# A change to a kernel

A Trainium2 kernel in raw Bass. Each change is traced through the code before it is run; then its result is given, and at the end why.

## The inputs

From the reference program:

~~~python
D_MODEL = 2048
BATCH = 1
SEQ = 256
DEPTH = 1
D_FF = 5632
A_HEADS = 8
A_HEAD_DIM = 128
Q_LORA = 512
KV_LORA = 256
IDX_HEADS = 16
IDX_DIM = 128
TOPK_MAX = 256
Q_BLOCK = 128
B_HEADS = 8
B_HEAD_DIM = 128
CONV_WIDTH = 4
CHUNK = 64
B_WIDTH = B_HEADS * B_HEAD_DIM
D_MIX = A_HEADS * A_HEAD_DIM + B_WIDTH
IN_SPLITS = (Q_LORA, KV_LORA, IDX_DIM, IDX_HEADS, B_WIDTH, B_WIDTH, B_WIDTH, B_WIDTH, B_HEADS, B_HEADS)
D_IN = sum(IN_SPLITS)
DEEPNORM_ALPHA = (2.0 * DEPTH) ** 0.25
DEEPNORM_BETA = (8.0 * DEPTH) ** -0.25
EPS = 1e-6
kernel_name = 'hybrid_dsa_gdn_macaron_block'
~~~

The reference program's inputs, by name, type and shape:

~~~text
x: float32 [1, 256, 2048]
ffn1_w_gate: float32 [1, 2048, 5632]
ffn1_w_up: float32 [1, 2048, 5632]
ffn1_w_down: float32 [1, 5632, 2048]
ln1_g: float32 [1, 2048]
ln1_b: float32 [1, 2048]
w_in: float32 [1, 2048, 5024]
q_norm_g: float32 [1, 512]
kv_norm_g: float32 [1, 256]
w_uq: float32 [1, 512, 8, 128]
w_uk: float32 [1, 8, 128, 256]
w_uv: float32 [1, 8, 256, 128]
w_q_idx: float32 [1, 512, 2048]
k_idx_ln_g: float32 [1, 128]
k_idx_ln_b: float32 [1, 128]
conv_w: float32 [1, 4, 3072]
a_log: float32 [1, 8]
dt_bias: float32 [1, 8]
o_norm_g: float32 [1, 128]
w_out: float32 [1, 2048, 2048]
ln2_g: float32 [1, 2048]
ln2_b: float32 [1, 2048]
ffn2_w_gate: float32 [1, 2048, 5632]
ffn2_w_up: float32 [1, 2048, 5632]
ffn2_w_down: float32 [1, 5632, 2048]
ln3_g: float32 [1, 2048]
ln3_b: float32 [1, 2048]
~~~

## The kernel

This version passes the check below. Parts that the changes do not touch are left out, as marked.

~~~python
from contextlib import ExitStack
import concourse.bass as bass
from concourse import mybir
ALU = mybir.AluOpType
ACT = mybir.ActivationFunctionType
F32 = mybir.dt.float32
F32R = mybir.dt.float32r
I32 = mybir.dt.int32
AX_X = mybir.AxisListType.X
P = 128
BANK = 512
EPS = 1e-6
ALPHA = 2.0 ** 0.25
UNIT_KT = 2
RAW_SLOTS = 8
SPLIT_SLOTS = 3
# ... lines 17 to 21 left out
KB = 1024
# ... lines 23 to 26 left out
def ring_place(u, units, slots):
    if slots != SPLIT_SLOTS:
        return u % slots
    back = {0: 0, 1: 2, 2: 1}[units % slots]
    middle = max(1, units // 2)
    steps_back = min(max(u - middle, 0), back)
    return (u - 2 * steps_back) % slots
class Stream:
# ... lines 35 to 48 left out
    def index(self, p, it, u):
        return it * self.phases[p].units + (self.base[p] + u)
# ... lines 51 to 55 left out
        earlier = sum(ring_place(v, n, RAW_SLOTS) == s for v in range(u))
        return it * (16 * self.uses(self.phases[p], s)) + 16 * (self.loads[p][s] + earlier + 1)
    def freed(self, p, it, u, slots):
# ... lines 59 to 66 left out
        else:
            prev = [v for v in range(n) if ring_place(v, n, slots) == s]
            c = prev[-1] - n + 1 if prev else -n
            if not over:
                if p > 0:
                    m = self.phases[p - 1].units
                    prev = [v for v in range(m) if ring_place(v, m, slots) == s]
                    before = prev[-1] - m + 1 if prev else -m
                    c = max(c, before) if self.phases[p].iters > 1 else before
                elif isinstance(it, int) and it == 0:
                    return None
        return it * n + (self.base[p] + c)
def hybrid_block(nc, x, x_t, ffn1_w_gate, ffn1_w_up, ffn1_w_down, ln1_g, ln1_b, w_in, q_norm_g, kv_norm_g,
# ... lines 80 to 83 left out
    KT = D // P
# ... lines 85 to 94 left out
    TAPS = conv_w.shape[1]
    S = T * P
# ... lines 97 to 106 left out
    KU = KT // UNIT_KT
    DOWN_U = FT // UNIT_KT
# ... lines 109 to 111 left out
    F1GU, F1D, WA, WZ, WB, WC, WQI, WUQ, WO, F2GU, F2D = range(11)
    QI_CHUNKS, UQ_CHUNKS, QU = IH * ID // BANK, AH * AD // BANK, QT // UNIT_KT
    st = Stream([
        Phase("ffn1 gate and up", GATE_CHUNKS, 2 * KU, BANK),
        Phase("ffn1 down", OUT_CHUNKS, DOWN_U, BANK),
        Phase("w_in: latents and index key", 1, A_ITERS * KU, A_W),
# ... lines 118 to 120 left out
        Phase("w_q_idx", 1, QI_CHUNKS * QU, BANK),
        Phase("w_uq", 1, UQ_CHUNKS * QU, BANK),
        Phase("w_out", OUT_CHUNKS, KU, BANK),
        Phase("ffn2 gate and up", GATE_CHUNKS, 2 * KU, BANK),
# ... lines 125 to 131 stand in the diff
        def at(name, offset, shape, dt=F32):
            return nc.alloc_sbuf_tensor_at(name, shape, dt, offset=offset)
        def mz(name, kb, shape, dt=F32):
            return at(name, MZ + int(kb * KB), shape, dt)
        raw = at("raw", base, [P, RAW_SLOTS, UNIT_KT, BANK])
        whi = at("whi", base + 32 * KB, [P, SPLIT_SLOTS, UNIT_KT, BANK], F32R)
        wlo = at("wlo", base + 44 * KB, [P, SPLIT_SLOTS, UNIT_KT, BANK], F32R)
        xT = at("xT", base + 56 * KB, [P, KT, 2, S], F32R)
        resid = at("resid", base + 88 * KB, [P, T, D])
        hT = mz("hT", 0, [P, FT, 2, S], F32R)
        edge = mz("edge", 16, [P, EDGES, 2, UNIT_KT, BANK], F32R)
# ... lines 143 to 146 left out
        qkvT = mz("qkvT", 0, [P, CONV_TILES, S])
        zab = mz("zab", 24, [P, T, Z_COLS])
        lat = mz("lat", 90.5, [P, T, A_COLS])
        xs = mz("xs", 40, [P, 4, S + TAPS - 1])
# ... lines 151 to 157 left out
        th = mz("th", 66.5, [P, 4, S])
# ... lines 159 to 162 left out
        cqT = mz("cqT", 90.5, [P, QT, 2, S], F32R)
        ckv = mz("ckv", 58.5, [P, T, KR])
        ckvT = mz("ckvT", 60.5, [P, RT, S])
        kidxT = mz("kidxT", 62.5, [P, S])
# ... lines 167 to 181 left out
        qidxT = at("qidxT", base + 56 * KB, [P, IH, S])
        qT = at("qT", base + 72 * KB, [P, AH, S])
        wuk = at("wuk", base + 80 * KB, [P, RT, AH, AD])
        sel = mz("sel", 12, [P, T, S])
        ndist_i = mz("ndist_i", 12, [P, T, S], I32)
# ... lines 187 to 228 left out
        acc0 = psum("acc0", [P, 2, BANK])
        acc1 = psum("acc1", [P, 2, BANK])
# ... lines 231 to 238 left out
        sem = Sems()
        raw_loaded = [sem(f"raw_loaded{i}") for i in range(RAW_SLOTS)]
        hi_done, lo_done, unit_used = sem("hi_done"), sem("lo_done"), sem("unit_used")
        acc0a_done = sem("acc0a_done")
        acc0_free = [sem("acc0a_free"), sem("acc0b_free")]
        acc1_free = [sem("acc1a_free"), sem("acc1b_free")]
# ... lines 245 to 247 left out
        def load_unit(sp, p, it, u, src):
            s = ring_place(u, st.phases[p].units, RAW_SLOTS)
            free = st.freed(p, it, u, RAW_SLOTS)
            if free is not None:
                wait(sp, lo_done, free)
# ... lines 253 to 275 left out
        def split_hi(act, p, it, u):
# ... lines 277 to 279 left out
            act.wait_ge(raw_loaded[r], st.loaded(p, it, u))
            if free is not None:
                wait(act, unit_used, free)
            act.activation(hi[:, s, :, 0:w], raw[:, r, :, 0:w], ACT.Copy).then_inc(hi_done, 1)
        def split_lo(dve, p, it, u):
# ... lines 285 to 287 left out
            dve.wait_ge(hi_done, st.index(p, it, u + 1))
            dve.tensor_tensor(lo[:, s, :, 0:w], raw[:, r, :, 0:w], hi[:, s, :, 0:w].bitcast(F32),
                              ALU.subtract).then_inc(lo_done, 1)
        def token_mm(pe, p, it, u, acc, half, stat, kt0, first, last):
# ... lines 292 to 294 left out
            for k in range(UNIT_KT):
                kt = kt0 + k
# ... lines 297 to 302 left out
        def unit_mm(pe, p, it, u, acc, free, n_chunk, moving, stat, kt0, first, last, a_done=None):
            n = st.phases[p].units
            s = ring_place(u, n, SPLIT_SLOTS)
            pe.wait_ge(lo_done, st.index(p, it, u + 1))
            for half in range(2):
                if first and n_chunk is not None:
                    wait(pe, free[half], n_chunk)
                if moving == "w":
                    ins = token_mm(pe, p, it, u, acc, half, stat, kt0, first, last)
                else:
                    for c in range(2):
                        cols = slice((2 * half + c) * P, (2 * half + c) * P + P)
                        o = acc[:, half, c * S:c * S + S]
                        for k in range(UNIT_KT):
                            hi, lo = stat[:, kt0 + k, 0, :], stat[:, kt0 + k, 1, :]
                            end = last and k == UNIT_KT - 1
                            pe.matmul(o, whi[:, s, k, cols], hi, start=first and k == 0 and c == 0,
                                      stop=False, skip_group_check=True)
                            pe.matmul(o, whi[:, s, k, cols], lo, start=False, stop=False,
                                      skip_group_check=True)
                            ins = pe.matmul(o, wlo[:, s, k, cols], hi, start=False, stop=end,
                                            skip_group_check=True)
                if half == 0 and last and a_done is not None:
                    ins.then_inc(a_done, 1)
            ins.then_inc(unit_used, 1)
        def exit_units(pe, p, stat, by_tile, entry):
            n, it = st.phases[p].units, st.phases[p].iters - 1
            for half in range(2):
                for u in range(n - by_tile, n):
                    if half == 0:
                        pe.wait_ge(lo_done, st.index(p, it, u + 1))
# ... lines 334 to 336 left out
                    if half == 1:
                        ins.then_inc(unit_used, 1)
                if half == 0:
                    ins.then_inc(acc0a_done, 1)
        def halves(bank):
            return bank.rearrange("p (k s) -> p k s", k=2)
# ... lines 343 to 358 left out
        def tile_to_xT_pe(pe, e, q, t):
# ... lines 360 to 363 left out
            pe.wait_ge(sem("ln_out"), 2 * OUT_CHUNKS * (e - 1) + NORM_ORDER.index((q, t)) + 1)
# ... lines 365 to 368 left out
        def tile_to_xT_act(act, e, q, t):
            act.wait_ge(sem("xT_ps"), quarter_of(e, q, t))
            act.activation(xT[:, 4 * q:4 * q + 4, 0, t * P:t * P + P],
                           quarter_bank(q, t).rearrange("p (k s) -> p k s", k=4), ACT.Copy).then_inc(sem("xT_hi"), 1)
# ... lines 373 to 379 left out
        def entry_units(pe, e, p):
            def half_unit(v, half):
                c, k = ENTRY[v]
                pe.wait_ge(lo_done, st.index(p, 0, v + 1))
                pe.wait_ge(sem("xT_lo"), 4 + quarter_of(e, k // 2, half))
                if k == 0:
                    pe.wait_ge((acc0_free, acc1_free)[c][half], (n0, n1)[c][p])
                ins = token_mm(pe, p, 0, v, (acc0, acc1)[c], half, xT, 2 * k, k == 0, k == KU - 1)
                if half == 1:
                    ins.then_inc(unit_used, 1)
                elif c == 0 and k == KU - 1:
                    ins.then_inc(acc0a_done, 1)
# ... lines 392 to 455 left out
        def first_hi(act, kt, landed, done):
            act.wait_ge(landed, 16)
            act.activation(xT[:, kt, 0, :], x_raw[:, kt, :], ACT.Copy).then_inc(done, 1)
        def to_xT_act(act, q):
            if q == 0:
                first_hi(act, slice(0, UNIT_KT), sem("x_first"), sem("xT_hi_first"))
                split_first_hi(act)
                split_hi(act, F1GU, 0, 1)
                first_hi(act, slice(UNIT_KT, 4), sem("x_loaded0"), sem("xT_hi"))
                return
            first_hi(act, slice(4 * q, 4 * q + 4), sem(f"x_loaded{q}"), sem("xT_hi"))
# ... lines 467 to 474 left out
        def to_xT_dve(dve, q):
            if q == 0:
                first_lo(dve, slice(0, UNIT_KT), sem("xT_hi_first"), 1, sem("xT_lo_first"))
                split_first_lo(dve)
                split_lo(dve, F1GU, 0, 1)
                first_lo(dve, slice(UNIT_KT, 4), sem("xT_hi"), 1, sem("xT_lo"))
                return
            first_lo(dve, slice(4 * q, 4 * q + 4), sem("xT_hi"), q + 1, sem("xT_lo"))
# ... lines 483 to 494 left out
        def norm_columns(dve, e, t, cols, done):
            dve.wait_ge(sem("ln_rstd"), T * e + t + 1)
            dve.wait_ge(sem("ln_gains"), 32 * (e + 1))
            dve.scalar_tensor_tensor(out=resid[:, t, cols], in0=resid[:, t, cols], scalar=mv[:, t, 0:1],
                                     in1=ln_g[:, cols], op0=ALU.subtract, op1=ALU.mult).then_inc(sem("ln_mid"), 1)
            dve.wait_ge(sem("ln_mid"), done)
            dve.scalar_tensor_tensor(out=resid[:, t, cols], in0=resid[:, t, cols], scalar=rstd[:, t:t + 1],
                                     in1=ln_b[:, cols], op0=ALU.mult, op1=ALU.add).then_inc(sem("ln_out"), 1)
# ... lines 503 to 539 left out
        def split_first_hi(act):
            for k, (landed, done) in enumerate(((sem("raw_first"), sem("first_split")), (raw_loaded[0], hi_done))):
                act.wait_ge(landed, 16)
                act.activation(whi[:, 0, k, :], raw[:, 0, k, :], ACT.Copy).then_inc(done, 1)
# ... lines 544 to 548 left out
        def first_unit_mm(pe):
            for k in range(UNIT_KT):
                pe.wait_ge((sem("first_split"), lo_done)[k], 2 - k)
# ... lines 552 to 558 left out
            ins.then_inc(unit_used, 1)
# ... lines 560 to 582 left out
        def hT_pe(pe, f, c):
            for half in range(2):
                pe.wait_ge(acc1_free[half], c + n1[GU[f]])
# ... lines 586 to 590 left out
        def hT_act(act, f, c):
            act.wait_ge(sem("hT_ps"), c + f * GATE_CHUNKS)
            act.activation(hT[:, bass.ds(4 * (c - 1), 4), 0, :], tp_pair(0), ACT.Copy).then_inc(sem("hT_hi"), 1)
# ... lines 594 to 598 left out
        def gate_times_up(dve, f, c):
            dve.wait_ge(unit_used, st.index(GU[f], c, 0))
            for t in range(T):
                dve.wait_ge(acc0_free[t], c + n0[GU[f]])
                dve.tensor_tensor(gated[:, t], gated[:, t], acc1[:, t], ALU.mult).then_inc(acc1_free[t], 1)
# ... lines 604 to 638 left out
        def ffn_act(act, f, last):
            def gate_up(c, prev):
# ... lines 641 to 643 left out
                for u in range(LEAD if prev or f == 0 else ENTRY_SPLITS, 2 * KU + LEAD):
# ... lines 645 to 649 left out
                    if u == gate_read:
                        act.wait_ge(unit_used, st.index(GU[f], c, gate_read - 1))
                        if prev or f > 0:
                            act.wait_ge(sem("hT_ps"), c + f * GATE_CHUNKS)
                        act.activation(gated[:], acc0[:], ACT.Tanh, scale=0.5).then_inc(sem("tanh_gate"), 1)
# ... lines 655 to 666 left out
        def resid_add(dve, p, c, scale, in_phase, t):
            cols = bass.ds(c * BANK, BANK)
            if t == 0:
                dve.wait_ge(acc0a_done, c + (n0[p] + 1))
            else:
                dve.wait_ge(unit_used, st.index(p, c, in_phase))
            dve.scalar_tensor_tensor(out=resid[:, t, cols], in0=acc0[:, t], scalar=scale,
                                     in1=resid[:, t, cols], op0=ALU.mult, op1=ALU.add)\
               .then_inc(acc0_free[t], 1)
        def resid_stats(dve, p, c, t):
            dve.wait_ge(acc0_free[t], c + (n0[p] + 1))
# ... lines 678 to 692 left out
        def ffn_dve(dve, f, last):
            def gate_up(c, prev):
# ... lines 695 to 699 left out
                for u in range(LEAD if prev or f == 0 else ENTRY_SPLITS, 2 * KU + LEAD):
# ... lines 701 to 705 left out
                    if u == gate_read:
                        dve.wait_ge(sem("tanh_gate"), c + (f * GATE_CHUNKS + 1))
                        for t in range(T):
                            dve.scalar_tensor_tensor(out=gated[:, t], in0=gated[:, t], scalar=1.0, in1=acc0[:, t],
                                                     op0=ALU.add, op1=ALU.mult).then_inc(acc0_free[t], 1)
# ... lines 711 to 806 left out
        def mixer_pool(pool):
            pool.wait_ge(unit_used, st.index(WA, 0, 0))
# ... lines 809 to 813 left out
            pool.wait_ge(unit_used, st.index(WZ, 0, 0))
            pool.memset(xs[:, :, 0:TAPS - 1], 0.0).then_inc(sem("xs_th_free"), 1)
            pool.wait_ge(sem("lat_ss"), 2 * T)
            pool.wait_ge(sem("k_mv"), T)
            pool.tensor_scalar(rs[:, 0], ss[:, 0], 1.0 / QR, EPS, ALU.mult, ALU.add).then_inc(sem("lat_rs"), 1)
            pool.tensor_scalar(rs[:, 1], ss[:, 1], 1.0 / KR, EPS, ALU.mult, ALU.add).then_inc(sem("lat_rs"), 1)
            pool.tensor_scalar(rs[:, 2], kmv[:, :, 1], EPS, None, ALU.add).then_inc(sem("lat_rs"), 1)
# ... lines 821 to 872 left out
            for lvl in range(1, LEVELS + 1):
# ... lines 874 to 884 left out
                if lvl == 1:
                    pool.wait_ge(unit_used, st.index(WQI, 0, 0))
# ... lines 887 to 891 left out
            pool.iota(ndist_i[:], pattern=[[-P, T], [1, S]], base=0, channel_multiplier=-1).then_inc(sem("ndist"), 1)
# ... lines 893 to 908 left out
            for t in range(T):
                ro = sm("ro")[:, t]
                pool.wait_ge(sem("o_ms"), t + 1)
                pool.tensor_scalar(ro, sm("sso")[:, t], EPS, None, ALU.add).then_inc(sem("o_r"), 1)
# ... lines 913 to 915 left out
            pool.wait_ge(unit_used, st.index(WO, 2, 0))
# ... lines 917 to 920 left out
        def score_bank(i):
            return halves(tp[:, (i + 2) % 4])
        def kT_bank(pair):
            return halves((acc0, acc1)[pair // 2][:, pair % 2])
        def att_first(h):
            return acc0[:, h // 4, (h % 4) * P:(h % 4) * P + P]
        def att_second(h):
            return halves(tp[:, h // 2])[:, h % 2, :]
        def o_bank(h):
            return (acc0[:, 0], acc0[:, 1], tp[:, 2], tp[:, 3])[h % 4][:, 0:S]
        def all_heads(acc):
            return acc[:].rearrange("p b (h c) -> p (b h) c", h=4)
        def yT_banks(q):
            return (acc1[:], tp[:, 0:2])[q].rearrange("p b (k s) -> p (b k) s", k=2)
        def z_of(t):
            return zab[:, t, 0:BW].rearrange("p (h d) -> p h d", d=BD)
        def mixer_act(act):
            def read_tile(p, c, units, dst, t, col0=0):
                if t == 0:
                    act.wait_ge(acc0a_done, c + (n0[p] + 1))
                else:
                    act.wait_ge(unit_used, st.index(p, c, units))
                w = st.phases[p].width
                act.activation(dst[:, t, bass.ds(c * w + col0, w)], acc0[:, t, 0:w], ACT.Copy)\
                   .then_inc(acc0_free[t], 1)
            def read_latents(c, t):
                act.wait_ge(unit_used, st.index(WA, 0, (KU + 4, 2 * KU)[c]))
                act.activation(lat[:, t, c * A_W:c * A_W + A_W], (acc0, acc1)[c][:, t, 0:A_W], ACT.Copy)\
                   .then_inc((acc0_free, acc1_free)[c][t], 1)
# ... lines 950 to 953 left out
            entry_splits_act(act, 1, WA)
            for u in range(ENTRY_SPLITS, 2 * KU + LEAD):
                split_hi(act, WA, 0, u)
                if u in (13, 14):
                    read_latents(0, u - 13)
# ... lines 959 to 965 stand in the diff
                               accum_out=ss[:, 1, t:t + 1]).then_inc(sem("lat_ss"), 1)
            for u in range(LEAD, KU):
                split_hi(act, WZ, 0, u)
                if u in (2, 3):
                    read_latents(1, u - 2)
                if u in (4, 5):
                    latent_squares(u - 4)
# ... lines 973 to 998 stand in the diff
                qkv_chunk(c, True)
            act.wait_ge(sem("lat_norm"), 3 * T)
            def square_group(g):
# ... lines 1002 to 1004 left out
                if g < 4:
                    act.activation(group(ktok, *GROUPS[g]), heads4(token_bank(g)), ACT.Copy).then_inc(sem("ktok"), 1)
            for c in range(C_ITERS):
                for u in range(LEAD, KU + LEAD):
                    i = c * KU + u
                    split_hi(act, WC, c, u)
                    if i == 2:
                        act.wait_ge(sem("lat_ps"), 1)
                        act.activation(cqT[:, :, 0, :], tp_pair(0), ACT.Copy).then_inc(sem("cqT_hi"), 1)
                    if i == 3:
                        act.activation(ckvT[:], halves(tp[:, 2]), ACT.Copy).then_inc(sem("latT"), 1)
                        act.activation(kidxT[:], tp[:, 3, 0:S], ACT.Copy).then_inc(sem("latT"), 1)
# ... lines 1017 to 1032 left out
                    if 13 <= i < 17:
                        n = i - 13
                        act.wait_ge(sem("v_ps"), n + 1)
                        act.activation(group(vb, *GROUPS[n]), heads4(v_bank(n)), ACT.Copy).then_inc(sem("vtok"), 1)
# ... lines 1037 to 1040 left out
                    if 17 <= i < 21:
# ... lines 1042 to 1044 left out
                        act.activation(kbT[:, n % 2], heads4(kbT_bank(n)), ACT.Copy).then_inc(sem("kbT"), 1)
                    if u >= KU:
                        read_tile(WC, c, KU, zab, u - KU)
            def x_first(t):
                act.wait_ge(sem("x0_ps"), t + 1)
                act.activation(xinv[:, t], heads8(x_bank(t)), ACT.Copy).then_inc(sem("x0"), 1)
            x_first(0)
            for w in range(LATENT_UNITS):
# ... lines 1053 to 1055 left out
                if u % QU == QU - 1:
                    j, dst = u // QU, (qidxT if p == WQI else qT)
                    for half in range(2):
                        if half == 0:
                            act.wait_ge(acc0a_done, n0[p] + j + 1)
                        else:
                            act.wait_ge(unit_used, st.index(p, 0, u + 1))
                        act.activation(dst[:, 4 * j + 2 * half:4 * j + 2 * half + 2, :], halves(acc0[:, half]),
                                       ACT.Copy).then_inc(acc0_free[half], 1)
                if w == 0:
                    x_first(1)
                for m in items_behind(w):
                    lvl, kind, t = item(m)
                    if kind == 0:
                        act.wait_ge(sem("t1_ps"), T * (lvl - 1) + t + 1)
                        rows = slice(0, P) if lvl <= LEVELS else LOWER
                        act.activation(t1[rows, t], heads8(x_bank(t)[rows]), ACT.Copy).then_inc(sem("t1"), 1)
                    if kind == 2:
                        act.wait_ge(sem("x_ps"), T * (lvl - 1) + t + 1)
                        rows = slice(0, P) if lvl < LEVELS else UPPER
                        act.activation(xinv[rows, t], heads8(x_bank(t)[rows]), ACT.Copy).then_inc(sem("x_up"), 1)
                if w % 2:
                    split_hi(act, p, 0, u + LEAD)
                if 1 <= w < 5:
                    t, cols = (w - 1) // 2, slice(BANK * ((w - 1) % 2), BANK * ((w - 1) % 2) + BANK)
                    act.wait_ge(acc0_free[t], n0[WQI])
                    wait(act, sem("z"), w - 2)
                    act.activation(thz[:, w % 2], zab[:, t, cols], ACT.Tanh, scale=0.5).then_inc(sem("thz"), 1)
# ... lines 1084 to 1089 left out
            for pair in range(AH // 2):
                act.wait_ge(sem("kT_ps"), pair + 1)
                act.activation(kT[:, 2 * pair:2 * pair + 2, :], kT_bank(pair), ACT.Copy).then_inc(sem("kT"), 1)
# ... lines 1093 to 1104 left out
            def values(t):
                act.wait_ge(sem("vatt_ps"), t + 1)
                act.activation(vatt[:, t], all_heads((acc1, acc0)[t]), ACT.Copy).then_inc(sem("vatt"), 1)
# ... lines 1108 to 1113 left out
            for b in range(2):
                four("state", b + 1, b, state, acc1)
            act.wait_ge(sem("o0_ps"), 1)
            act.activation(o_first[:], all_heads(acc0), ACT.Copy).then_inc(sem("o_out"), 1)
            exps(2)
            for b in range(2):
                four("vnew1", b + 1, b, vnew1, acc1)
# ... lines 1121 to 1123 left out
            act.activation(pT0[:, :, 0:P], tp[:, 0:2].rearrange("p b (h q) -> p (b h) q", h=4), ACT.Copy)\
               .then_inc(sem("pT_part0"), 1)
            act.wait_ge(sem("oq_ps"), 1)
            act.activation(o_state[:], all_heads(acc0), ACT.Copy).then_inc(sem("o_out"), 1)
            def second_keys(i):
                act.wait_ge(sem("pT_ps"), i + 1)
                act.activation(pT1[:, SOFTMAX[i][1]], heads4(pT_bank(i, 1)), ACT.Copy).then_inc(sem(f"pT_part{i}"), 1)
            second_keys(1)
            act.wait_ge(sem("o1_ps"), 1)
            act.activation(o_second[:], all_heads(acc1), ACT.Copy).then_inc(sem("o_out"), 1)
            second_keys(2)
            def oT_hi(h):
                act.wait_ge(sem("oT_ps"), h + 1)
                act.activation(xT[:, h, 0, :], o_bank(h), ACT.Copy).then_inc(sem("oT_hi"), 1)
# ... lines 1138 to 1142 left out
            for q in range(2):
                split_hi(act, WO, 0, 3 + q)
                act.wait_ge(sem("yT_ps"), q + 1)
                act.activation(xT[:, AH + 4 * q:AH + 4 * q + 4, 0, :], yT_banks(q), ACT.Copy)\
# ... lines 1147 to 1152 left out
            for u in range(LEAD, KU + SPLIT_SLOTS):
                split_hi(act, WO, OUT_CHUNKS - 1, u)
        def gate_exps(act):
            act.wait_ge(sem("gate_in"), 2)
# ... lines 1157 to 1163 left out
        def mixer_dve(dve):
            entry_splits_dve(dve, 1, WA)
            for u in range(ENTRY_SPLITS, 2 * KU + LEAD):
                split_lo(dve, WA, 0, u)
            key = slice(QR + KR, QR + KR + ID)
# ... lines 1169 to 1175 stand in the diff
                    dve.wait_ge(sem("k_stats"), t + 1)
                    dve.bn_aggr(kmv[:, t], kstats[:, t]).then_inc(sem("k_mv"), 1)
                dve.tensor_scalar(widx[:], lat[:, :, QR + KR + ID:A_COLS], W_SCALE, None, ALU.mult)\
                   .then_inc(sem("widx"), 1)
            def latent_norms(t):
# ... lines 1181 to 1189 left out
                dve.scalar_tensor_tensor(out=lat[:, t, key], in0=lat[:, t, key], scalar=rs[:, 2, t:t + 1],
                                         in1=ki_b[:], op0=ALU.mult, op1=ALU.add).then_inc(sem("lat_norm"), 1)
            for u in range(LEAD, KU + LEAD):
                split_lo(dve, WZ, 0, u)
                if u == 4:
# ... lines 1195 to 1201 stand in the diff
                        dst = qkvT[:, bass.ds(4 * c + j, 1), :].rearrange("p a s -> p (a s)")
                        w = cw[:, tap, bass.ds(4 * c + j, 1)]
                        if step == 0:
                            dve.tensor_scalar(dst, xs[:, j, tap:tap + S], w, None, ALU.mult)\
                               .then_inc(sem("conv_sum"), 1)
                        else:
# ... lines 1208 to 1213 stand in the diff
                                         in1=qkvT[:, bass.ds(4 * c, 4), :], op0=ALU.add, op1=ALU.mult)\
                   .then_inc(sem("xs_th_free"), 1)
            def gate_inputs():
                for t in range(T):
                    dve.wait_ge(acc0_free[t], n0[WB])
                dve.wait_ge(sem("delta_gains"), 48)
                dve.tensor_tensor(sm("xa"), zab[:, :, BW:BW + BH], dtb[:].unsqueeze(1).to_broadcast([P, T, BH]),
                                  ALU.add).then_inc(sem("gate_in"), 1)
                dve.wait_ge(sem("gate_in"), 1)
                dve.scalar_tensor_tensor(out=sm("ax"), in0=sm("xa"), scalar=-1.0, in1=sm("xa"), op0=ALU.mult,
                                         op1=ALU.max).then_inc(sem("gate_in"), 1)
# ... lines 1225 to 1232 stand in the diff
                dve.tensor_scalar(sm("beta"), sm("tb"), 0.5, 0.5, ALU.mult, ALU.add).then_inc(sem("beta"), 1)
# ... lines 1234 to 1242 stand in the diff
                    if u in (5, 6) and not prev:
# ... lines 1244 to 1249 stand in the diff
                qkv_chunk(c, True)
            def sum_group(g):
                i, t, hh = SQ_ORDER[g]
                dve.wait_ge(sem("qk_sq"), g + 1)
                dve.reduce_sum(sm(("rq", "rk")[i])[:, t, G8 * hh:G8 * hh + G8], heads4(sqs[:, g % 2]), AX_X)\
                   .then_inc(sem("qk_ss"), 1)
            def decay_differences(n):
# ... lines 1257 to 1259 left out
                for k in range(G8):
                    h = G8 * hh + k
                    dve.scalar_tensor_tensor(out=dT[:, t, h], in0=sum_bank(n)[:, k * P:k * P + P],
                                             scalar=sm("lk")[:, t, h:h + 1], in1=not_ahead[:],
                                             op0=ALU.subtract, op1=ALU.add).then_inc(sem("dT_diff"), 1)
# ... lines 1265 to 1275 left out
            def kk_times_decay(n):
# ... lines 1277 to 1279 left out
                for rows, cols in ((UPPER, slice(0, P)), (LOWER, LOWER)):
                    heads = slice(G8 * hh, G8 * hh + G8)
                    dve.tensor_tensor(aT[rows, t, heads, 0:cols.stop - cols.start], heads4(v_bank(n))[rows, :, cols],
                                      dT[rows, t, heads, cols], ALU.mult).then_inc(sem("kk_m"), 1)
# ... lines 1284 to 1286 left out
                dve.wait_ge(sem("dT"), n + 1)
                dve.tensor_tensor(group(aiT, t, hh), heads4(sum_bank(n)), group(dT, t, hh), ALU.mult)\
                   .then_inc(sem("qk_m"), 1)
            def y_first(t):
# ... lines 1291 to 1298 stand in the diff
            for c in range(C_ITERS):
                for u in range(LEAD, KU + LEAD):
                    i = c * KU + u
                    split_lo(dve, WC, c, u)
                    if i == 2:
                        conv(B_ITERS - 1, 1, range(0, 2))
                    if i == 3:
                        conv(B_ITERS - 1, 1, range(2, TAPS))
# ... lines 1307 to 1316 left out
                    if i == 12:
                        dve.wait_ge(sem("qk_ss"), SQ_GROUPS)
                        dve.tensor_scalar(two("rq"), two("rq"), 4 * EPS, None, ALU.add).then_inc(sem("qk_r"), 1)
# ... lines 1320 to 1323 left out
                    if i == 14:
                        factors()
                        dve.wait_ge(sem("gc"), 1)
                        dve.scalar_tensor_tensor(out=sm("lk"), in0=sm("lk"), scalar=0.5, in1=sm("gc"), op0=ALU.mult,
                                                 op1=ALU.add).then_inc(sem("gc"), 1)
# ... lines 1329 to 1338 left out
            for w in range(LATENT_UNITS):
# ... lines 1340 to 1344 left out
                for m in items_behind(w):
                    lvl, kind, t = item(m)
                    if kind == 1:
# ... lines 1348 to 1351 left out
                        elif lvl == LEVELS:
# ... lines 1353 to 1360 left out
                if 2 <= w < 10:
                    i = (w - 2) % 4
                    t, cols = i // 2, slice(BANK * (i % 2), BANK * (i % 2) + BANK)
                    if w < 6:
                        dve.wait_ge(sem("thz"), i + 1)
                        dve.scalar_tensor_tensor(out=zab[:, t, cols], in0=thz[:, (i + 1) % 2], scalar=1.0,
                                                 in1=zab[:, t, cols], op0=ALU.add, op1=ALU.mult)\
                           .then_inc(sem("z"), 1)
                    else:
                        dve.wait_ge(sem("z"), i + 1)
                        zt = zab[:, t, cols].rearrange("p (h d) -> p h d", d=BD)
# ... lines 1372 to 1374 left out
            for pair in range(SCORE_ITEMS // T):
                for hh in range(2):
                    for t in range(T):
# ... lines 1378 to 1382 left out
                        else:
                            dve.wait_ge(sem("score_acc"), T * (h - 1) + t + 1)
                            dve.scalar_tensor_tensor(out=dst, in0=src, scalar=w, in1=dst, op0=ALU.mult, op1=ALU.add)\
# ... lines 1386 to 1409 left out
            def logits(t, heads):
                n = (t + 1) * P
                for h in heads:
                    dve.wait_ge(sem("att_ps"), AH // 2 + h // 4 + 1 if t == 0 else h // 2 + 1)
                    slope = 2.0 ** (-8.0 * (h + 1.0) / AH)
                    dve.scalar_tensor_tensor(out=(prob0, prob1)[t][:, h, :], in0=ndist[:, t, 0:n],
                                             scalar=slope / A_SCALE, in1=(att_first, att_second)[t](h)[:, 0:n],
                                             op0=ALU.mult, op1=ALU.add).then_inc(sem("att_z"), 1)
            def select(i):
                t, heads = SOFTMAX[i]
                n, m = (t + 1) * P, heads.stop - heads.start
                prob = (prob0, prob1)[t][:, heads]
# ... lines 1422 to 1431 stand in the diff
                t, heads = SOFTMAX[i]
                n, m = (t + 1) * P, heads.stop - heads.start
                prob = (prob0, prob1)[t][:, heads]
                dve.wait_ge(sem("prob_exp"), EXPS[i])
# ... lines 1436 to 1446 left out
            for b in range(2):
                dve.wait_ge(sem("nkcd_ps"), b + 1)
                dve.tensor_scalar(nkcdT[:, 4 * b:4 * b + 4, :], heads4(acc0[:, b]), -1.0, None, ALU.mult)\
# ... lines 1450 to 1456 left out
            def o_mean_square(t):
                dve.wait_ge(sem("o_sq"), t + 1)
                dve.reduce_sum(sm("co")[:, t], o_squares[:, t], AX_X).then_inc(sem("o_red"), 1)
# ... lines 1460 to 1471 left out
            def oT_lo(h):
                dve.wait_ge(sem("oT_hi"), h + 1)
                dve.tensor_tensor(xT[:, h, 1, :], o_bank(h), xT[:, h, 0, :].bitcast(F32), ALU.subtract)\
# ... lines 1475 to 1482 left out
            for i in (1, 2):
                dve.wait_ge(sem("pT_ps"), i + 1)
                dve.tensor_copy(pT0[:, SOFTMAX[i][1], P:S], heads4(pT_bank(i, 0))).then_inc(sem(f"pT_part{i}"), 1)
# ... lines 1486 to 1489 left out
            dve.tensor_tensor(o_second[:], o_second[:], o_state[:], ALU.add).then_inc(sem("o_sum"), 1)
# ... lines 1491 to 1498 left out
            for q in range(2):
                split_lo(dve, WO, 0, 3 + q)
                dve.wait_ge(sem("y_hi"), q + 1)
                rows = xT[:, AH + 4 * q:AH + 4 * q + 4, :, :]
# ... lines 1503 to 1509 left out
                    split_lo(dve, WO, c, u)
                into_resid(dve, WO, c, 1.0 / ALPHA, KU)
            for u in range(LEAD, KU + SPLIT_SLOTS):
# ... lines 1513 to 1525 stand in the diff
                    pe.transpose(tp_pair(0)[:, k, t * P:t * P + P], lat[:, t, k * P:k * P + P], ident[:])
                for k in range(RT):
                    pe.transpose(halves(tp[:, 2])[:, k, t * P:t * P + P], ckv[:, t, k * P:k * P + P], ident[:])
                ins = pe.transpose(tp[:, 3, t * P:t * P + P], lat[:, t, QR + KR:QR + KR + ID], ident[:])
            ins.then_inc(sem("lat_ps"), 1)
            def token_major(g):
                i, t, hh = SQ_ORDER[g]
                if g < 2:
                    pe.wait_ge(acc1_free[g], n1[F2GU])
# ... lines 1535 to 1548 left out
            def v_tokens(n):
                t, hh = GROUPS[n]
                if n == 0:
                    pe.wait_ge(sem("cqT_lo"), 1)
                    pe.wait_ge(sem("xs_th_free"), B_ITERS + 1)
# ... lines 1554 to 1590 left out
                for k in range(G8):
                    h = G8 * hh + k
                    ins = pe.matmul(sum_bank(n)[:, k * P:k * P + P], kT_of(h, t), qT_of(h, t), start=True, stop=True)
                ins.then_inc(sem("qk_ps"), 1)
# ... lines 1595 to 1601 stand in the diff
                        ins = pe.matmul(x_bank(t)[rows, cols64(h)], yinv[rows, t, h], ident[rows, rows],
                                        start=True, stop=True)
                ins.then_inc(sem("x0_ps"), 1)
            def t1_mm(lvl, t):
# ... lines 1606 to 1641 left out
            for i in range(C_ITERS * KU):
                c, u = i // KU, i % KU
                unit_mm(pe, WC, c, u, acc0, acc0_free, c + n0[WC], "w", xT, 2 * u, u == 0, u == KU - 1, acc0a_done)
# ... lines 1645 to 1684 left out
            for half in range(2):
                pe.wait_ge(acc0_free[half], n0[WO])
# ... lines 1687 to 1801 left out
        def _(sp):
            def load_x_tiles(kt, landed):
                sp.dma_start(x_raw[:, kt, :], x_t[:, kt, :]).then_inc(landed, 16)
            def load_x(q):
                load_x_tiles(slice(UNIT_KT if q == 0 else 4 * q, 4 * q + 4), sem(f"x_loaded{q}"))
            load_x_tiles(slice(0, UNIT_KT), sem("x_first"))
# ... lines 1808 to 1812 left out
            for n, (t, c0, c1) in enumerate(LAST_PIECES):
                sp.wait_ge(sem("ln_out"), 2 * T * OUT_CHUNKS + n + 1)
                cols = slice(c0, c1)
                sp.dma_start(out_v[:, t, cols], resid[:, t, cols]).then_inc(sem("stored"), 16)
# ... lines 1817 to 1819 left out
        def _(pool):
# ... lines 1821 to 1825 left out
            pool.wait_ge(unit_used, st.index(F1D, OUT_CHUNKS - 1, KT // UNIT_KT))
# ... lines 1827 to 1829 left out
            pool.wait_ge(unit_used, st.index(F2D, OUT_CHUNKS - 1, KT // UNIT_KT))
# ... lines 1831 to 1876 left out
~~~

## The check

Each version is built for the chip and then run in the instruction-level simulator with its race detector on. The run must end, and the outputs must be finite and agree with the reference within bounds. A version can fail by a data race, a semaphore race, a deadlock, NaN or inf, wrong values, a read of memory that it has not written, or a refusal by the build. The simulator fills memory that was never written with NaN and refuses most reads of bytes that still belong to an earlier tile.

## Change 1, to the kernel above

~~~diff
--- before.py
+++ after.py
@@ -125,7 +125,7 @@
         Phase("ffn2 down", OUT_CHUNKS, DOWN_U, BANK),
     ])
     n0 = {F1GU: 0, F1D: 11, WA: 15, WZ: 16, WB: 17, WC: 23, WQI: 26, WUQ: 30, WO: 32, F2GU: 36, F2D: 47}
-    n1 = {F1GU: 0, WA: 11, F2GU: 12}
+    n1 = {F1GU: 0, WA: 11, WB: 12, F2GU: 15}
     with ExitStack() as ctx:
         base = 16512
         MZ = base + 104 * KB
@@ -959,7 +959,7 @@
             squares = squares_room[:]
             def latent_squares(t):
                 act.wait_ge(acc0_free[t], n0[WZ])
-                act.wait_ge(acc1_free[t], n1[F2GU])
+                act.wait_ge(acc1_free[t], n1[WB])
                 act.activation(squares[:, 1024 * t:1024 * t + QR], lat[:, t, 0:QR], ACT.Square,
                                accum_out=ss[:, 0, t:t + 1]).then_inc(sem("lat_ss"), 1)
                 act.activation(squares[:, 1024 * t + QR:1024 * t + QR + KR], lat[:, t, QR:QR + KR], ACT.Square,
@@ -973,26 +973,19 @@
             read_acc0(WZ, 0, KU, zab, C_ITERS * C_W)
             def conv_tanh(c):
                 act.wait_ge(sem("conv_sum"), c * 16 + 16)
+                act.wait_ge(sem("xs_th_free"), c + 1)
                 act.activation(th[:], qkvT[:, bass.ds(4 * c, 4), :], ACT.Tanh, scale=0.5)\
                    .then_inc(sem("qkv_tanh"), 1)
             def qkv_chunk(c, prev):
                 for u in range(LEAD, KU + LEAD):
                     split_hi(act, WB, c, u)
-                    if u == 4 and prev:
+                    if u == 5 and prev:
                         conv_tanh(c - 1)
                     if u == 4 and not prev:
                         gate_exps(act)
                     if u == 6 and not prev:
                         act.wait_ge(sem("gate_act"), 1)
                         act.activation(sm("spl"), sm("ax"), ACT.Ln, bias=1.0).then_inc(sem("gate_act"), 1)
-                act.wait_ge(sem("xs_th_free"), c + 1)
-                for half in range(2):
-                    if half == 0:
-                        act.wait_ge(acc0a_done, c + (n0[WB] + 1))
-                    else:
-                        act.wait_ge(unit_used, st.index(WB, c, KU))
-                    act.activation(xs[:, 2 * half:2 * half + 2, TAPS - 1:], halves(acc0[:, half]), ACT.Copy)\
-                       .then_inc(acc0_free[half], 1)
             qkv_chunk(0, False)
             act.wait_ge(sem("lat_ss"), 2 * T)
             with act.Fori(1, B_ITERS) as c:
@@ -1169,7 +1162,7 @@
             def key_stats():
                 for t in range(T):
                     dve.wait_ge(acc0_free[t], n0[WZ])
-                    dve.wait_ge(acc1_free[t], n1[F2GU])
+                    dve.wait_ge(acc1_free[t], n1[WB])
                 for t in range(T):
                     dve.bn_stats(kstats[:, t], lat[:, t, key]).then_inc(sem("k_stats"), 1)
                 for t in range(T):
@@ -1195,7 +1188,8 @@
                     key_stats()
             dve.wait_ge(sem("cw"), 16)
             def conv(c, half, steps):
-                dve.wait_ge(acc0_free[half], c + (n0[WB] + 1))
+                for bank in range(2):
+                    dve.wait_ge((acc0_free, acc1_free)[half][bank], c + ((n0, n1)[half][WB] + 1))
                 for step in steps:
                     tap = TAPS - 1 - step
                     for j in (2 * half, 2 * half + 1):
@@ -1208,6 +1202,20 @@
                             dve.wait_ge(sem("conv_sum"), c * 16 + 8 * half + 2 * (step - 1) + j % 2 + 1)
                             dve.scalar_tensor_tensor(out=dst, in0=xs[:, j, tap:tap + S], scalar=w, in1=dst,
                                                      op0=ALU.mult, op1=ALU.add).then_inc(sem("conv_sum"), 1)
+            def products_sum(c, j, prev):
+                if j == 0 and prev:
+                    dve.wait_ge(sem("conv_sum"), c * 16)
+                elif j == 0:
+                    dve.wait_ge(sem("xs_th_free"), 1)
+                if j % 2 == 0:
+                    dve.wait_ge(sem("qkv_part"), c * 2 + (j // 2 + 1))
+                elif j == 1:
+                    dve.wait_ge(acc0a_done, c + (n0[WB] + 1))
+                else:
+                    dve.wait_ge(unit_used, st.index(WB, c, KU))
+                parts = (acc0, acc1)[j // 2][:, j % 2].rearrange("p (n s) -> p s n", n=2)
+                dve.reduce_sum(xs[:, j, TAPS - 1:], parts, AX_X)\
+                   .then_inc((acc0_free, acc1_free)[j // 2][j % 2], 1)
             def conv_silu(c):
                 dve.wait_ge(sem("qkv_tanh"), c + 1)
                 dve.scalar_tensor_tensor(out=qkvT[:, bass.ds(4 * c, 4), :], in0=th[:], scalar=1.0,
@@ -1225,8 +1233,8 @@
             def gates():
                 dve.wait_ge(sem("gate_act"), 4)
                 dve.scalar_tensor_tensor(out=sm("sp"), in0=sm("xa"), scalar=0.0, in1=sm("spl"), op0=ALU.max,
-                                         op1=ALU.add).then_inc(sem("gate_mid"), 1)
-                dve.wait_ge(sem("gate_mid"), 1)
+                                         op1=ALU.add).then_inc(sem("gate_in"), 1)
+                dve.wait_ge(sem("gate_in"), 3)
                 dve.scalar_tensor_tensor(out=sm("g"), in0=sm("sp"), scalar=-1.0,
                                          in1=alog[:].unsqueeze(1).to_broadcast([P, T, BH]), op0=ALU.mult,
                                          op1=ALU.mult).then_inc(sem("g"), 1)
@@ -1234,9 +1242,9 @@
             def qkv_chunk(c, prev):
                 for u in range(LEAD, KU + LEAD):
                     split_lo(dve, WB, c, u)
-                    if u == 2 and prev:
+                    if u == 3 and prev:
                         conv(c - 1, 1, range(TAPS))
-                    if u == 5 and prev:
+                    if u == 6 and prev:
                         conv_silu(c - 1)
                     if u == 3 and not prev:
                         gate_inputs()
@@ -1244,6 +1252,8 @@
                         latent_norms(u - 5)
                     if u == 8 and not prev:
                         gates()
+                for j in range(4):
+                    products_sum(c, j, prev)
                 conv(c, 0, range(TAPS))
             qkv_chunk(0, False)
             with dve.Fori(1, B_ITERS) as c:
@@ -1291,8 +1301,8 @@
                 dve.wait_ge(sem("kk_m"), 4 * (t + 1))
                 dve.tensor_tensor(yinv[:, t], aT[:, t, :, 0:HALF],
                                   pair_quarter[:, 0].unsqueeze(1).to_broadcast([P, BH, HALF]), ALU.mult)\
-                   .then_inc(sem("pairs"), 1)
-                dve.wait_ge(sem("pairs"), t + 1)
+                   .then_inc(sem("y0"), 1)
+                dve.wait_ge(sem("y0"), 2 * t + 1)
                 dve.tensor_tensor(yinv[:, t], ident_quarter[:].unsqueeze(1).to_broadcast([P, BH, HALF]),
                                   yinv[:, t], ALU.subtract).then_inc(sem("y0"), 1)
             dve.wait_ge(sem("masks"), MASKS)
@@ -1422,10 +1432,10 @@
                 dve.wait_ge(sem("sel"), T)
                 dve.wait_ge(sem("att_z"), AH * t + heads.stop)
                 dve.tensor_tensor(prob, prob, sel[:, t, 0:n].unsqueeze(1).to_broadcast([P, m, n]), ALU.add)\
-                   .then_inc(sem("att_sel"), 1)
-                dve.wait_ge(sem("att_sel"), i + 1)
+                   .then_inc(sem("att_max"), 1)
+                dve.wait_ge(sem("att_max"), 2 * i + 1)
                 dve.reduce_max(amax[:, t, heads], prob, AX_X).then_inc(sem("att_max"), 1)
-                dve.wait_ge(sem("att_max"), i + 1)
+                dve.wait_ge(sem("att_max"), 2 * i + 2)
                 dve.tensor_scalar(nmax[:, t, heads], amax[:, t, heads], -A_SCALE, None, ALU.mult)\
                    .then_inc(sem("att_nmax"), 1)
             def normalise(i):
@@ -1513,13 +1523,29 @@
                 split_lo(dve, WO, OUT_CHUNKS - 1, u)
             exit_tiles(dve, 1, WO, 1.0 / ALPHA)
         def mixer_pe(pe):
+            def qkv_unit(c, u):
+                s = ring_place(u, KU, SPLIT_SLOTS)
+                pe.wait_ge(lo_done, st.index(WB, c, u + 1))
+                for j in range(4):
+                    bank = (acc0, acc1)[j // 2][:, j % 2]
+                    if u == 0:
+                        pe.wait_ge((acc0_free, acc1_free)[j // 2][j % 2], c + (n0, n1)[j // 2][WB])
+                    cols = slice(j * P, j * P + P)
+                    for k in range(UNIT_KT):
+                        kt = UNIT_KT * u + k
+                        pe.matmul(bank, whi[:, s, k, cols], xT[:, kt, :, :], start=u == 0 and k == 0, stop=False,
+                                  skip_group_check=True)
+                        ins = pe.matmul(bank[:, 0:S], wlo[:, s, k, cols], xT[:, kt, 0, :], start=False,
+                                        stop=u == KU - 1 and k == UNIT_KT - 1, skip_group_check=True)
+                    if u == KU - 1 and j < 3:
+                        ins.then_inc(acc0a_done if j == 1 else sem("qkv_part"), 1)
+                ins.then_inc(unit_used, 1)
             entry_units(pe, 1, WA)
             for u in range(KU):
                 unit_mm(pe, WZ, 0, u, acc0, acc0_free, n0[WZ], "w", xT, 2 * u, u == 0, u == KU - 1, acc0a_done)
             with pe.Fori(0, B_ITERS) as c:
                 for u in range(KU):
-                    unit_mm(pe, WB, c, u, acc0, acc0_free, c + n0[WB], "x", xT, 2 * u, u == 0, u == KU - 1,
-                            acc0a_done)
+                    qkv_unit(c, u)
             pe.wait_ge(sem("lat_norm"), 3 * T)
             for t in range(T):
                 for k in range(QT):
@@ -1595,7 +1621,7 @@
             def cols64(h):
                 return slice(h * HALF, h * HALF + HALF)
             def x_first(t):
-                pe.wait_ge(sem("y0"), t + 1)
+                pe.wait_ge(sem("y0"), 2 * t + 2)
                 pe.wait_ge(sem("kbT"), 4)
                 for h in range(BH):
                     for rows in QUARTERS:
~~~

### Trace

1. The diff, in order.
 - `n1`: `WB: 12` is new, and `F2GU` goes from 12 to 15. These are bases for waits on `acc1_free`.
 - `latent_squares` and `key_stats`: the `acc1_free` wait uses `n1[WB]` = 12.
 - ACT `conv_tanh` gains a wait on `xs_th_free`, and its place moves from u=4 to u=5. The ACT copies from `acc0` to `xs` are removed.
 - DVE `conv` waits on both banks of `acc0` or `acc1`.
 - New DVE `products_sum`: PSUM `acc0`/`acc1` to `xs`, semaphores `qkv_part`, `acc0a_done`, `unit_used`, `acc*_free`.
 - `gate_mid`, `pairs` and `att_sel` are folded into `gate_in`, `y0` and `att_max`.
 - DVE `conv` moves to u=3 and `conv_silu` to u=6; four `products_sum` calls end each chunk.
 - New PE `qkv_unit` replaces `unit_mm` for WB. `x_first` waits for `y0` at 2t+2.

2. Matmul in `qkv_unit`. `bank` is [128, 512] fp32, 2048 bytes, one whole bank. The moving operand `xT[:, kt, :, :]` is 2 x 256 = 512 columns, the most one matmul may take. `start` is set at u=0, k=0 once per bank, and that first write covers all 512 columns, so every `has_written` bit of the bank is cleared and then set (the Trainium skill, PSUM page). The `wlo` product adds into columns 0 to 255, which are set by then. The four j use four different banks, so no group clears another's bits. Column 0:256 holds whi·hi + wlo·hi and 256:512 holds whi·lo; their sum is the old three-product value.

3. `products_sum` operands. `rearrange("p (n s) -> p s n", n=2)` gives [128, 256, 2], reduced along X to 256 values in `xs[:, j, 3:259]`. It is one PSUM input on VectorE with an SBUF output, which is legal.

4. Completion waits of `products_sum`. PE increments `qkv_part` at j=0 and j=2, `acc0a_done` at j=1, `unit_used` at j=3. For c=0 the DVE waits for `qkv_part` 1, `acc0a_done` 18, `qkv_part` 2, and the last unit of chunk 0. For c=5 the values are 11, 23, 12. One engine makes each increment in order, those of `qkv_part` two per chunk. The increment sits on the last matmul of the bank, and matmuls complete in program order. This closes.

5. Are the old contents of `xs` still being read when it is rewritten? `conv(c-1, 1)` runs at u=3 of chunk c, and `products_sum(c, 0, True)` waits for `conv_sum` c*16, which counts all 16 steps of each earlier chunk. For c=0 it waits for `xs_th_free` 1, the memset. Closed by `dve.wait_ge(sem("conv_sum"), c * 16)`.

6. `conv_tanh(c)` overwrites `th`, last read by `conv_silu(c-1)`. `xs_th_free` is 1 after the memset and c+1 after `conv_silu(c-1)`, so the new wait covers it. Can it hang? In chunk 1, DVE issues `split_lo` 3 and `conv(0, 1)`, then splits 4 to 6, then `conv_silu(0)`; ACT issues `conv_tanh(0)` after `split_hi` 5. `split_lo` 6 needs `split_hi` 6, which follows `conv_tanh(0)`, which needs only `conv_sum` 16 from u=3 and `xs_th_free` 1. No cycle.

7. Folded semaphores. `gate_in` has 2 from `gate_inputs`, and ACT's wait for 2 precedes the third increment through `gate_act` 4. `y0` now counts two per t: waits 1, 3 inside and 2, 4 in `x_first`. `att_max` counts two per i: 2i+1 and 2i+2. All increments of each printed semaphore come from the DVE, in order. These close on the printed lines.

8. How many times is `acc1_free` raised in WB? The loop count comes from `n0`: WB 17, WC 23, with one `acc0_free` per bank per chunk, so B_ITERS = 6. As a second count, `qkvT` fills 24 KiB up to `zab`, that is 24 tiles of 256 fp32, and a chunk covers 4 tiles: 6 chunks. `products_sum` with j=2 raises `acc1_free[0]` and j=3 raises `acc1_free[1]`, once per chunk. Starting from 12 after `read_latents` the value becomes 18, and `conv(5, 1)` itself waits for 5 + 12 + 1 = 18.

9. The table says `F2GU: 15`. Does another line lower the count by 3? `n0` runs on through every phase without a reset, and `acc1_free` in the printed code is only raised. In the passing version F2GU equalled WA plus one; the value now needed by the same rule is 12 + 6 = 18. The base is 3 too low.

10. First user, `token_major(g)`: `pe.wait_ge(acc1_free[g], n1[F2GU])`, so 15. That value is reached after chunk c=2, while c=5 raises it to 18. By the time PE is past WB, the last `products_sum` of `acc1[g]` may still be pending. Its banks and any further waits are in lines left out, so a race here is possible rather than shown.

11. Second user, `hT_pe` with f=1: `pe.wait_ge(acc1_free[half], c + n1[GU[f]])`. This wait is what says that `gate_times_up(c)` has written `gated[:, half]`. For c=1 the wait is 16, but the count is already 18 at the start of ffn2, and `gate_times_up(1)` raises it to 19. For c=5 the wait is 20, already passed when chunk 2 was multiplied. For c=11 the wait is 26, met after chunk 8, while the required value is 29. Each wait is three chunks behind.

12. Does another edge order the same access? `gate_times_up(c)` waits for `unit_used`, the end of chunk c-1, then for `acc0_free`, and multiplies `gated` by `acc1`. PE's transposes of `gated` have in the printed code only the stale wait. Some `lo_done` waits of later units may lie before them; their positions are in lines left out. The last chunk has no following gate-and-up chunk, so there the units of the down phase would have to give that cover. Nothing printed orders the DVE write of `gated` before the PE read.

13. The matmuls of the up half in F2GU use the same base: `entry_units` waits for `n1[F2GU]` = 15, met early, and the base for later chunks is c + 15. Whether PE may also start chunk c's write with `start` into `acc1` while DVE still reads the previous chunk there depends on the `lo_done` waits and on lines left out. The PSUM page of the Trainium skill makes a TensorE write and a VectorE read of one bank × quadrant a collision. No value is too high, so no wait hangs.

14. Weighing. The new matmul, the sums, the `xs` hand-off and the folded semaphores close. `n1[F2GU]` = 15 against a true count of 18 does not: waits meant to protect `acc1` and `gated` pass three chunks early, possibly at `token_major`, and throughout ffn2. Wrong values would follow, but the unordered pair of accesses is met first under a race detector. The forecast is a data race between PE and DVE on `acc1` or `gated`.

Verdict before the run: it fails with a data race (chance of passing: 4 in 100).

### Result

The version failed with a data race.

~~~text
PsumBankConflict: PSUM bank conflict (core 0): PE WRITE(acc1) and the earlier DVE READ(acc1) both use PSUM bank 2, partitions 0-31, and nothing orders them: the earlier instruction is DVE instruction #569 and engine PE is only synchronized with DVE instructions through #568.
Prior Instruction I-3633 : DVE TensorReduce wait:S[s_qkv_part]>=R[DVE_tmp_3630] out=[dt.float32@xs_62_set+521:[[1036, 128], [1, 256]]] in=[dt.float32@acc1_set:[[1024, 128], [1, 256], [256, 2]]] op=AluOpType.add axis=AxisListType.X  update:S[s_acc1a_free]++1
Current Instruction I-6890 :  PE Matmult wait:S[s_acc1a_free]>=15 out=[dt.float32@acc1_set:[[1024, 128], [1, 128]]] in=[dt.float32@ident_118_set:[[128, 128], [1, 128]], dt.float32@qkvT_59_set+2048:[[6144, 128], [1, 128]]] start_tensor_calc=True stop_tensor_calc=True is_transpose=True tile_size=(128, 128) tile_position=(0, 0) 
~~~

## Trying a fix

Step 9 of the trace found this: the base `n1[F2GU]` is 15 where 12 + 6 = 18 is needed. The message is its step 10 case: PE's transpose into `acc1` waits `acc1a_free` >= 15, while the reduce of DVE instruction #569, waiting on `qkv_part`, still reads PSUM bank 2.

~~~diff
--- before.py
+++ after.py
@@ -126,5 +126,5 @@
     ])
     n0 = {F1GU: 0, F1D: 11, WA: 15, WZ: 16, WB: 17, WC: 23, WQI: 26, WUQ: 30, WO: 32, F2GU: 36, F2D: 47}
-    n1 = {F1GU: 0, WA: 11, WB: 12, F2GU: 15}
+    n1 = {F1GU: 0, WA: 11, WB: 12, F2GU: 18}
     with ExitStack() as ctx:
         base = 16512
~~~

With 18, `token_major` waits for the sixth `products_sum` of its `acc1` bank, and `hT_pe`, `entry_units` and the later chunks of ffn2 regain their exact counts. The increments before ffn2 number 11 + 1 + 6 = 18 per bank, so no wait should hang. What remains is a second fault that this early stop hid: left-out lines may use `acc1` or a folded semaphore, and the later phases have not yet been run. The printed counts close, which weighs for a pass. Chance of passing: 85 in 100.

The patched version passed the check.

The run confirms that base 18 clears the reported conflict and that no wait hangs, in the simulator and not on a chip. The patch cures the fault: it restores the count that every user of `n1[F2GU]` needs and takes nothing from the change. `token_major` now waits for the sixth sum of its bank, which is order that its write needs. The waits of ffn2 were mended by the same constant and not tested apart.

## Why change 1 failed

The code's own count decides: each user of `n1[F2GU]` needs every earlier increment of `acc1_free`. Before the change WB left `acc1` alone, so base 12 covered `read_latents`, its last earlier reader. Now `qkv_unit` in chunk c=5 waits for 17, which leaves only that chunk's sums from `acc1` unordered. On a chip, by the Trainium skill's PSUM page, overlap raises `PSUM_COLLISION`; an early write would destroy unread sums (not run).

The trace in hindsight. Steps 8 and 9 decided it, and they hold. For `hT_pe` at c=11 the recount also gives a wait of 26 against 29. Step 10 left `token_major` open because its other waits are left out; the message settles it as the first conflict. Step 12 on `gated` and step 13 on later up-half matmuls rest partly on left-out lines. The failing run stopped before ffn2, so neither was seen to fail. Both come from the same base, which the patched version sets to 18, and that version passed.

To carry over. When a phase starts to use a buffer with a running free count, multiply the increments per loop trip by the trips, add that to the phase's own base, and compare the sum with the next user's base constant.
